# A change to a kernel

A Trainium2 kernel in raw Bass. Each change is traced through the code before it is run; then its result is given, and at the end why.

## The inputs

From the reference program:

~~~python
D_MODEL = 1024
BATCH = 1
SEQ = 256
DEPTH = 1
LRU_WIDTH = 1024
LRU_HEADS = 16
LRU_HEAD_DIM = LRU_WIDTH // LRU_HEADS
LRU_CONV = 4
LRU_C = 8.0
HYENA_WIDTH = 1024
HYENA_ORDER = 2
HYENA_CONV = 3
FILTER_EMB = 33
FILTER_BANDS = (FILTER_EMB - 1) // 2
FILTER_HIDDEN = 64
DECAY_FAST = 0.3
DECAY_SLOW = 1.5
DECAY_TARGET = 1e-2
N_BRANCHES = 2
IN_COLS = 2 * LRU_WIDTH + (HYENA_ORDER + 1) * HYENA_WIDTH + N_BRANCHES * D_MODEL
N_EXPERTS = 16
CAPACITY_FACTOR = 2
D_FF_EXPERT = 2 * D_MODEL
EPS = 1e-6
DEPTH_2 = 2
CHUNK = 64
N_MEM = 256
HEAD_DIM = 64
A_HEADS = 6
A_WIDTH = A_HEADS * HEAD_DIM
A_DECAY_LORA = 32
A_ICLR_LORA = 32
A_VRES_LORA = 32
A_GATE_LORA = 64
A_GN_EPS = 64e-5
A_PROJ = 3 * A_WIDTH + A_DECAY_LORA + A_ICLR_LORA + A_GATE_LORA
B_HEADS = 6
B_WIDTH = B_HEADS * HEAD_DIM
B_PREV_CHUNKS = 8
B_BAND = (B_PREV_CHUNKS + 1) * CHUNK
REL_MAX = 256
N_REL = CHUNK - 1 + REL_MAX + 1
C_GROUPS = 4
C_GROUP_DIM = 64
C_WIDTH = C_GROUPS * C_GROUP_DIM
X_HEADS = 4
def setup_inputs(seed=0):
    out = dict(first_inputs(seed))
    for name, value in second_inputs(seed + 1).items():
        if name != "x":
            out[name + "_2"] = value
    return out
def setup_inputs(seed=0):
    import zlib
    import numpy as np
    out = dict(_drawn_inputs(seed))
    spreads = {}
    factors = {'g_mix': 3.905,
     'lru_b_r': 8.0,
     'lru_b_i': 8.0,
     'conv_b_b': 8.0,
     'filt_b1': 5.806,
     'filt_b2': 2.816,
     'filt_freq': 8.0,
     'g_ffn': 3.399,
     'g_final': 4.459,
     'a_k_k_2': 8.0,
     'a_gn_b_2': 6.207,
     'b_q_gain_2': 5.756,
     'b_k_gain_2': 5.164,
     'norm_cross_2': 4.269,
     'norm_mem_2': 2.908,
     'x_q_gain_2': 4.378,
     'x_k_gain_2': 4.433}
    for name, (base, spread) in spreads.items():
        noise = np.random.default_rng([zlib.crc32(name.encode()), seed]).standard_normal(out[name].shape)
        drawn = base * np.exp(spread * noise) if base else spread * noise
        out[name] = __import__('jax').numpy.asarray(drawn.astype(out[name].dtype))
    for name, factor in factors.items():
        out[name] = (out[name] * factor).astype(out[name].dtype)
    return out
~~~

## The kernel

This version passes the check below. Parts that the changes do not touch are left out, as marked.

~~~python
import math
from contextlib import ExitStack
import numpy as np
import concourse.bass as bass
from concourse import mybir
F32 = mybir.dt.float32
F32R = mybir.dt.float32r
ALU = mybir.AluOpType
ACT = mybir.ActivationFunctionType
AXX = mybir.AxisListType.X
P = 128
T = 256
TT = T // P
D = 1024
KD = D // P
SLOT = 2048
RING = 4
ERING = 16
# ... lines 19 to 24 left out
FSTEPS = FF // 256
AW = 384
HP = AW // P
# ... lines 28 to 33 stand in the diff
def param_columns():
    cols, at = {}, 0
    sizes = [("g_mix", 8), ("conv_a_w", 32), ("conv_a_b", 8), ("lru_b_r", 16), ("lru_b_i", 16),
# ... lines 37 to 50 left out
    cols, at = {}, 0
# ... lines 52 to 95 left out
    tt = np.linspace(0.0, 1.0, T, dtype=f4)[:, None]
# ... lines 97 to 102 left out
def stream_plan():
    plan = []
    for part, first, count in (("a_x", 0, 4), ("hy_v", 8, 4), ("hy_x1", 12, 4), ("hy_x2", 16, 4),
                               ("a_gate", 4, 4), ("gates", 20, 8)):
        plan += [(part, i, "w_in", first + i) for i in range(count)]
    for part in ("w_a_out", "w_b_out", "w_o"):
        plan += [(part, i, part, i) for i in range(4)]
    moe = len(plan)
    after = []
# ... lines 112 to 126 left out
class Banks:
    def __init__(self, plan, banks, sems):
        self.banks, self.sems, self.reader, self.count, self.at = banks, sems, [], [], {}
        seen = {"act": 0, "dve": 0, None: 0}
        for g, (key, reader) in enumerate(plan):
# ... lines 132 to 136 left out
    def bank(self, key):
        return self.banks[self.at[key] % 4]
    def was_read(self, eng, key):
        g = self.at[key]
        eng.wait_ge(self.sems[self.reader[g]], self.count[g])
    def claim(self, pe, key):
        g = self.at[key]
        assert g == self.next, (key, g, self.next)
        self.next += 1
        if g >= 4 and self.reader[g - 4]:
            pe.wait_ge(self.sems[self.reader[g - 4]], self.count[g - 4])
        return self.banks[g % 4]
def dense_plan():
    plan = []
    for part, count, reader in (("a_x", 4, "dve"), ("hy_v", 4, "dve"), ("hy_x1", 4, "dve"), ("hy_x2", 4, "dve"),
                                ("a_gate", 4, "act"), ("gates", 8, "act"),
                                ("w_a_out", 4, "dve"), ("w_b_out", 4, "dve"), ("w_o", 4, "dve")):
        plan += [((part, i), reader) for i in range(count)]
    plan += [(("moe", i), None) for i in range(4)]
    def ffn(l, which):
        for f in range(FSTEPS):
            plan.append(((which, l, "gate", f), "dve"))
# ... lines 159 to 166 stand in the diff
def small_plan():
    plan = []
    def add(reader, *key):
        plan.append((key, reader))
    add("act", "norm", "g_mix")
    for part in ("v", "x1"):
# ... lines 173 to 197 left out
    for tt in range(TT):
# ... lines 199 to 203 left out
    for l in range(LAYERS):
# ... lines 205 to 224 left out
                add("act", "lora", l, kind, i)
        if l:
# ... lines 227 to 249 stand in the diff
        add("act", "norm", f"norm_cross{l}")
        add("act", "xnorm", l, "q", 0)
# ... lines 252 to 262 left out
def program(nc, A, out):
    ctx = ExitStack()
    with ctx:
# ... lines 266 to 272 left out
        def S(name):
            if name not in sems:
                sems[name] = ctx.enter_context(nc.semaphore(name))
            return sems[name]
        PCOL, npc = param_columns()
        CCOL, ncc = constant_columns()
        par = sb("par", [P, npc])
        con = sb("con", [P, ncc])
        ring = [sb(f"ring{i}", [P, SLOT]) for i in range(RING)]
        x = sb("x", [P, KD, T])
        sq = sb("sq", [P, KD, T])
# ... lines 284 to 292 left out
        scr, halves = shared("scr", SCR, [("halves", [P, 2 * KD * T])])
        ctx.enter_context(nc.sbuf_tensor("scr_rest", [P, SCR - 2 * KD * T], F32))
        psd = [ctx.enter_context(nc.psum_tensor(f"psd{i}", [P, 512], F32)) for i in range(4)]
        psx = [ctx.enter_context(nc.psum_tensor(f"psx{i}", [P, 512], F32)) for i in range(4)]
        def at(kib, *shape, parts=P):
            n = math.prod(shape)
            v = scr[0:parts, int(kib * 256):int(kib * 256) + n]
            assert kib * 256 + n <= SCR
            names = " ".join("abcd"[:len(shape)])
            return v if len(shape) == 1 else v.rearrange(
                f"p ({names}) -> p {names}", **{k: s for k, s in zip("abcd", shape)})
        def pc(name, i=0, lo=0, hi=P):
            return par[lo:hi, PCOL[name] + i:PCOL[name] + i + 1]
        def cst(name, n):
            return con[:, CCOL[name]:CCOL[name] + n]
        ident, ones, bones = cst("ident", P), cst("ones", P), cst("bones", P)
        eps_col = con[:, CCOL["eps"]:CCOL["eps"] + 1]
        gneps_col = con[:, CCOL["gneps"]:CCOL["gneps"] + 1]
        plan, MOE, after = stream_plan()
# ... lines 312 to 328 left out
        DB = Banks(dense_plan(), psd, d_read)
        XB = Banks(small_plan(), psx, x_read)
# ... lines 331 to 335 left out
        def x_ready(eng, *key):
            eng.wait_ge(x_done, XB.at[key] + 1)
            return XB.bank(key)
# ... lines 339 to 359 left out
        def tri(bank, n=P):
            return bank[:, 0:HP * n].rearrange("p (q n) -> p q n", q=HP)
# ... lines 362 to 365 left out
        def x_made(eng, part, l, i):
            if part == "g_final":
                eng.wait_ge(h_ready, 4 * NORMS.index(part) + i + 1)
# ... lines 369 to 372 left out
        def hx_at(kib, *shape):
            n = math.prod(shape)
            names = " ".join("abcd"[:len(shape)])
            return hx[:, int(kib * 256):int(kib * 256) + n].rearrange(
                f"p ({names}) -> p {names}", **{k: s for k, s in zip("abcd", shape)})
# ... lines 378 to 393 left out
        mem_n, kv_w = (x, sq), at(32, SLOT)
# ... lines 395 to 397 left out
        fa_hi, fa_lo = (halves[:, i * 1024:(i + 1) * 1024].rearrange("p (f i t) -> p f i t", f=2, i=2) for i in (2, 3))
        ycat, pb, ts = at(0, 8, T), at(8, NPB, T), at(29, 10, T)
# ... lines 400 to 416 stand in the diff
        probT = at(81, 6, 3, P)
        up, wa, wb = at(45, 2, 16 + T), at(48, 2, 16 + T), at(51, 2, 16 + T)
# ... lines 419 to 431 left out
        def _(pe):
            act_halves = (h_hi, h_lo)
            def done(ins):
                ins.then_inc(x_done, 1)
# ... lines 436 to 446 left out
            def norm(g, first=0, last=4):
                q = NORMS.index(g)
                b = XB.bank(("norm", g)) if first else XB.claim(pe, ("norm", g))
                if g in SUMMED:
                    pe.wait_ge(squares_summed, SUMMED.index(g) + 1)
# ... lines 452 to 455 left out
                for k in range(2 * first, 2 * last):
                    if k % 2 == 0:
                        pe.wait_ge(sq_ready, 4 * q + k // 2 + 1)
                    mm = pe.matmul(b[:, 0:T], ones, squares_of.get(g, sq)[:, k, :], start=(k == 0), stop=(k == KD - 1),
                                   skip_group_check=True)
# ... lines 461 to 468 left out
            def dense(key, rhs=act_halves, g=None, ready=None):
# ... lines 470 to 474 left out
                for m, k in tiles:
                    if g is not None and m == 0 and k % 2 == 0:
                        pe.wait_ge(h_ready, 4 * NORMS.index(g) + k // 2 + 1)
# ... lines 478 to 662 left out
            def expert(pair, e, keys):
# ... lines 664 to 683 left out
                mm.then_inc(S("turned"), 1)
# ... lines 685 to 729 left out
            for l in range(LAYERS):
# ... lines 731 to 806 left out
                if l:
# ... lines 808 to 810 left out
                    done(mm)
                    XB.was_read(pe, ("vdown", l))
                    for i in range(2):
                        b = m2(XB.claim(pe, ("vup", l, i)))
                        for m in range(2 if i == 0 else 1):
                            c = (2 * i + m) * P
# ... lines 817 to 834 stand in the diff
                                w(p)
                            b = XB.claim(pe, (name, l, tt, p))
                            for q in range(HP):
                                for r in rows:
                                    mm = pe.matmul(tri(b, n)[r, q, :], MATS[lhs][p][r, q, :], rhs(p, q)[r, :],
                                                   start=True, stop=True)
                            done(mm)
                    def mat(name):
                        return lambda p, q: MATS[name][p][:, q, :]
                    def pair(name, lhs, rhs, n=64):
                        b = [XB.claim(pe, (name, l, tt, p)) for p in range(2)]
                        for q in range(HP):
                            for i in range(P // n):
                                for p in range(2):
                                    o, part = slice(n * i, n * i + n), slice(tt * P + n * i, tt * P + n * i + n)
                                    mm = pe.matmul(tri(b[p], n)[o, q, :], lhs[rows[p], q, part], rhs[rows[p], q, part],
                                                   start=True, stop=True)
                                    if (q, i) == (HP - 1, P // n - 1):
                                        done(mm)
                    def after(*names):
# ... lines 855 to 929 stand in the diff
                            mm = pe.matmul(b[:, m, :], bones, src[:, 2 * i + m, :], start=True, stop=True)
                        done(mm)
                pe.wait_ge(S("mix_cat"), l + 1)
                for i in range(4):
                    dense((("mix_out", l), i))
# ... lines 935 to 975 left out
        def _(act):
            def read(ins):
                ins.then_inc(x_read["act"], 1)
            def copy(o, i):
                return act.activation(o, i, ACT.Copy)
            def cut_weights(j, n):
                act.wait_ge(land[n % RING], 16 * (j // RING + 1))
                words = KD * P if n in half_slot else SLOT
                for half in range(2):
                    c = slice(half * words // 2, (half + 1) * words // 2)
                    act.activation(w_hi[j % 2][:, c], ring[n % RING][:, c], ACT.Copy).then_inc(hi_cut, 1)
            cutter = Cutter(act, cut_weights)
            pieces = [0]
            def cut_act(src, hi, ready=None):
# ... lines 990 to 994 left out
                copy(hi, src).then_inc(S("act_hi_cut"), 1)
# ... lines 996 to 1002 left out
            def norm(g, part=None, l=None, src=None, hi=h_hi, each=None, between=None, before_cut=None, mid=None):
                q = NORMS.index(g)
                src = x if src is None else src
# ... lines 1006 to 1022 left out
            def scaled_hi(g, i, hi):
# ... lines 1024 to 1027 left out
                ins.then_inc(S("act_hi_cut"), 1)
# ... lines 1029 to 1054 left out
            act.activation(tiny[:, 16:32], tiny[:, 0:16], ACT.Exp, scale=-1.0).then_inc(S("lam_exp"), 1)
# ... lines 1056 to 1102 left out
            for i in range(2):
                cut_ahead(cutter, ("w_a_out", 2 * i))
                act.wait_ge(S("filt_red"), i + 1)
                act.activation(sq[0:64, 1 + i, :], sq[0:64, 1 + i, :], ACT.Sin).then_inc(S("filt_sin"), 1)
# ... lines 1107 to 1133 left out
            def expert(pair, e, keys):
# ... lines 1135 to 1137 left out
                    act.wait_ge(S("turned"), 2 * pair + e + 1)
                    copy(actT[:, :, :], psd[0][:, :].rearrange("p (b n) -> p b n", b=4)).then_inc(S("actT"), 1)
# ... lines 1140 to 1143 left out
                    copy(kv_st, psd[0][:, :]).then_inc(S("kv_read"), 1)
                    act.wait_ge(slots_done, PAIR * pair + first + ESLOTS)
                    copy(ye[:, 0, :], psd[2][:, :]).then_inc(S("ye_ready"), 1)
                    if keys:
                        act.wait_ge(S("k_summed"), 2 * pair + e + 1)
                        act.activation(k_rs, psd[1][:, 0:T], ACT.Sqrt, bias=eps_col,
                                       scale=1.0 / 256).then_inc(S("k_root"), 1)
# ... lines 1151 to 1160 left out
            for l in range(LAYERS):
# ... lines 1162 to 1170 left out
                for i in range(11):
# ... lines 1172 to 1176 left out
                    if i == 8:
                        b = x_ready(act, "qk_norm", l, 0)
                        read(act.activation(rq, b[:, 0:12], ACT.Sqrt, bias=eps_col, scale=1.0 / 64))
                        for n in range(2):
                            b = m2(x_ready(act, "qk_norm", l, 1 + n))
                            read(act.activation(rs3[:, 2 * n:2 + n, :], b[:, 0:2 - n, :], ACT.Sqrt, bias=eps_col,
                                                scale=1.0 / 64))
# ... lines 1184 to 1200 left out
                for m in range(2):
                    ins = act.activation(ycat[:, 6 + m, :], b[:, m, :], ACT.Copy, scale=pc(f"c_pool_scale{l}", m))
                read(ins)
                act.wait_ge(S("kk_raw"), l + 1)
                act.activation(sq[:, 0:3, :], kk, ACT.Square).then_inc(S("kk_sq"), 1)
# ... lines 1206 to 1210 left out
                for kind, (dst, bias) in enumerate(((rt, "a_w0"), (aa, "a_a0"), (gg, None))):
                    for i in range(2):
                        b = m2(x_ready(act, "lora", l, kind, i))
                        for m in range(2 if i == 0 else 1):
                            j = 2 * i + m
                            ins = copy(dst[:, j, :], b[:, m, :]) if bias is None else act.activation(
                                dst[:, j, :], b[:, m, :], ACT.Sigmoid, bias=pc(f"{bias}{l}", j))
                        read(ins)
                if l:
                    b = x_ready(act, "vdown", l)
                    read(copy(vtmp, b[0:32, 0:T]))
                    for i in range(2):
                        b = m2(x_ready(act, "vup", l, i))
                        for m in range(2 if i == 0 else 1):
                            j = 2 * i + m
                            ins = act.activation(yy[:, j, :], b[:, m, :], ACT.Sigmoid, bias=pc("a_v0", j))
                        read(ins)
                act.wait_ge(S("decays"), l + 1)
                rate = math.exp(-0.5)
# ... lines 1230 to 1245 stand in the diff
                            b = x_ready(act, name, l, tt, p)
                            if name == "BV":
                                ab_p = ab[:, :, :].rearrange("p (q h) n -> p q h n", h=2)
# ... lines 1249 to 1254 stand in the diff
                for i in range(2):
                    b, m = m2(x_ready(act, "var", l, i)), 2 - i
                    read(act.activation(al[:, 2 * i:2 * i + m, :], b[:, 0:m, :], ACT.Sqrt, bias=gneps_col,
                                        scale=1.0 / 64))
                cut_acts(ycat, h_hi, (0, 1))
                cut_ahead(cutter, (("mix_out", l), 0))
# ... lines 1261 to 1284 left out
        def _(dve):
            def read(ins):
                ins.then_inc(x_read["dve"], 1)
            def dread(ins):
                ins.then_inc(d_read["dve"], 1)
            def tt_(o, a, b, op):
                return dve.tensor_tensor(o, a, b, op)
# ... lines 1292 to 1304 left out
            def low(src, hi, lo, i, flag):
                two = slice(2 * i, 2 * i + 2)
                cut_act(src[:, two, :], hi[:, two, :], lo[:, two, :]).then_inc(S(flag), 1)
            def cut_acts(src, flag=None, pieces_=range(4)):
# ... lines 1309 to 1312 left out
                if flag:
                    dve.drain().then_inc(S(flag), 1)
            def norm(g, dst=None, src=None, halves_=(h_hi, h_lo), before_cut=None, mid=None):
                src = x if src is None else src
# ... lines 1317 to 1319 left out
                dst = h if dst is None else dst
                if before_cut:
                    before_cut()
                for i in range(5):
                    if i < 4:
                        for k in (2 * i, 2 * i + 1):
                            ins = dve.scalar_tensor_tensor(out=dst[:, k, :], in0=src[:, k, :], scalar=pc(g, k),
                                                           in1=rstd[:, :], op0=ALU.mult, op1=ALU.mult)
                        ins.then_inc(S("act_made") if halves_ else h_ready, 1)
                    if i and halves_:
                        two = slice(2 * i - 2, 2 * i)
                        cut_act(dst[:, two, :], *(v[:, two, :] for v in halves_)).then_inc(h_ready, 1)
                if mid:
                    mid()
            def scaled_low(g, i, hi, lo):
# ... lines 1335 to 1339 left out
                ins.then_inc(h_ready, 1)
# ... lines 1341 to 1546 left out
            for i in range(4):
# ... lines 1548 to 1552 left out
                tt_(gated[:, two, :], gated[:, two, :], sq[:, two, :], ALU.add).then_inc(S("act_made"), 1)
# ... lines 1554 to 1631 left out
            for l in range(LAYERS):
# ... lines 1633 to 1717 left out
                dve.scalar_tensor_tensor(out=al[:, :, :], in0=kk, scalar=-1.0, in1=e3, op0=ALU.mult,
                                         op1=ALU.mult).then_inc(S("rw_scaled"), 1)
                dve.drain()
                dve.wait_ge(S("decay_exp"), 3 * l + 3)
# ... lines 1722 to 1788 stand in the diff
                    read(dve.scalar_tensor_tensor(out=yv, in0=b[:, 0:m, :], scalar=-1.0 / 64, in1=yv,
                                                  op0=ALU.mult, op1=ALU.add))
                dve.drain().then_inc(S("y_mean"), 1)
                for j in range(HP):
                    dve.scalar_tensor_tensor(out=e1[:, j, :], in0=r_[:, j, :], scalar=pc(f"a_r_k{l}", j),
# ... lines 1794 to 1860 left out
        def _(pool):
            def load(dst, src, flag):
                pool.dma_start(dst, src).then_inc(S(flag), 16)
# ... lines 1864 to 1907 left out
            for l in range(LAYERS):
# ... lines 1909 to 1921 left out
                src, start = up, 0
                for step, dst in ((1, wa), (2, wb), (4, wa), (8, wb)):
# ... lines 1924 to 1927 left out
                    r = slice(64 * half, 64 * half + 64)
                    inv_n = con[r, CCOL["invcnt"] + tile * T:CCOL["invcnt"] + (tile + 1) * T]
                    pool.tensor_tensor(sq[r, 6 + tile, :], dst[r, tile, 16:16 + T], inv_n, ALU.mult)
                    pool.drain()
                    src = dst
# ... lines 1933 to 1940 stand in the diff
                    XB.was_read(pool, ("vup", l, 1))
                    pool.tensor_tensor(vf, vf, v_, ALU.subtract)
                    pool.drain()
                    pool.tensor_tensor(vf, vf, yy, ALU.mult)
                    pool.drain()
                    pool.tensor_tensor(v_, v_, vf, ALU.add)
# ... lines 1947 to 1953 stand in the diff
                for i in range(4):
                    load(xv[:, :, i * 256:(i + 1) * 256], kv[l, 4 + i].rearrange("p (t c) -> p t c", t=TT),
# ... lines 1956 to 1959 left out
        def _(sp):
            def slot(n, src, words=SLOT):
                if n >= RING:
                    sp.wait_ge(lo_cut, 2 * (n - RING + 1))
                sp.dma_start(ring[n % RING][:, 0:words], src).then_inc(land[n % RING], 16)
            sp.dma_start(x[:, :, :], A["xT"].rearrange("(k p) t -> p k t", p=P)).then_inc(S("x_in"), 16)
            sp.dma_start(con[:, :], A["consts"]).then_inc(S("con_in"), 16)
            sp.dma_start(par[:, :], A["params"]).then_inc(S("par_in"), 16)
            for n, (_, _, name, i) in enumerate(plan):
                slot(n, A[name][i])
            def expert_slot(s, pair):
                e8, t = 16 * pair + 8 * (s // ESLOTS), s % ESLOTS
                dst = e_ring[s % ERING]
                if t < 16:
                    src = A["w_gate" if t < 8 else "w_up"][bass.ds(e8 + t % 8, 1), :, :]
                    src = src.rearrange("a p c -> (a p) c")
                else:
                    src = A["w_down"][bass.ds(e8 + t - 16, 1), :, :, :].rearrange("a i p c -> p (a i) c")
                    dst = dst.rearrange("p (i c) -> p i c", i=2)
                sp.dma_start(dst, src).then_inc(e_land[s % ERING], 16)
# ... lines 1980 to 1991 left out
            def kv_slot(l, j):
                sp.dma_start(kv_w, A["x_wkv"][l, bass.ds(j, 1), :, :].rearrange("a p c -> (a p) c")).then_inc(
# ... lines 1994 to 2011 left out
            for m, (_, _, name, (l, i)) in enumerate(after):
# ... lines 2013 to 2017 left out
                src, words = A[name][l, i], SLOT
                dst = ring[n % RING][:, :]
                if name.endswith("_wo") and name.startswith("ffn"):
                    src = src.rearrange("i p c -> p i c")
                    dst = dst.rearrange("p (i c) -> p i c", i=2)
                elif name == "mix_in" and i == 10:
                    src, dst = src[:, 0:KD * P], dst[:, 0:KD * P]
                sp.dma_start(dst, src).then_inc(land[n % RING], 16)
# ... lines 2026 to 2076 left out
        "mix_out": np.stack([tiles(w) for w in a["w_out_2"]]),
# ... lines 2078 to 2084 left out
    for which in ("ffn1", "ffn2"):
# ... lines 2086 to 2089 left out
    A, arrays = {}, {}
    for name, v in feed.items():
        arrays[f"in_{name}"] = np.ascontiguousarray(v)
        A[name] = nc.dram_tensor(f"in_{name}", v.shape, F32, kind="ExternalInput").ap()
# ... lines 2094 to 2097 left out
~~~

## The check

Each version is built for the chip and then run in the instruction-level simulator with its race detector on. The run must end, and the outputs must be finite and agree with the reference within bounds. A version can fail by a data race, a semaphore race, a deadlock, NaN or inf, wrong values, a read of memory that it has not written, or a refusal by the build. The simulator fills memory that was never written with NaN and refuses most reads of bytes that still belong to an earlier tile.

## Change 1, to the kernel above

~~~diff
--- before.py
+++ after.py
@@ -28,6 +28,7 @@
 NPB = 21
 CH = 32
 SUB = 16
+STATES = T // CH - 1
 GN_EPS = 64e-5
 L2 = 1.5 * 2.0 ** 23
 TWO_PI_HI, TWO_PI_LO = 6.28125, 2 * math.pi - 6.28125
@@ -159,8 +160,8 @@
             plan.append(((which, l, "up", f), "dve"))
     for l in range(LAYERS):
         ffn(l, "ffn1")
-        for part, count, reader in (("mix_in", 11, "dve"), ("mix_out", 4, "dve"), ("x_q", 4, "dve"),
-                                    ("x_o", 4, "dve")):
+        for part, count, reader in (("mix_in", 11, "dve"), ("state", STATES, "dve"), ("mix_out", 4, "dve"),
+                                    ("x_q", 4, "dve"), ("x_o", 4, "dve")):
             plan += [(((part, l), i), reader) for i in range(count)]
         ffn(l, "ffn2")
     return plan
@@ -227,23 +228,24 @@
             add("act", "vdown", l)
             for i in range(2):
                 add("act", "vup", l, i)
+        def turned(tt, names):
+            for x in names:
+                add("dve" if x == "b" else "act", "rw_tr", l, tt, x)
+        turned(0, "abkv")
         for tt in range(TT):
-            for x in "abkv":
-                add("dve" if x == "b" else "act", "rw_tr", l, tt, x)
-            for x, r in (("A", "dve"), ("AT", "dve"), ("BT", "dve"), ("CT", "dve"), ("DT", "dve"),
-                         ("P2", "act"), ("P2T", "act"), ("Q2", "dve"), ("P4", "act"), ("P4T", "act"), ("Q4", "dve"),
-                         ("P8", "act"), ("Q8", "dve"), ("TR", "act"), ("X1", "act"), ("Q32", "dve"),
-                         ("BV", "act"), ("WU", "act")):
+            for x, r in (("A", "dve"), ("AT", "dve"), ("P2", "act"), ("P2T", "act"), ("BT", "dve"), ("Q2", "dve"),
+                         ("P4", "act"), ("P4T", "act"), ("CT", "dve"), ("Q4", "dve"), ("P8", "act"), ("DT", "dve"),
+                         ("Q8", "dve"), ("TR", "act"), ("X1", "act"), ("BV", "act"), ("Q32", "dve"), ("WU", "act")):
                 for p in range(2):
                     add(r, x, l, tt, p)
-            for q in range(HP):
-                add("dve", "M", l, tt, q)
-                add("dve", "N", l, tt, q)
-                add("dve", "RY", l, tt, q)
-            for c in range(4):
-                add("dve", "S", l, tt, c)
-            for p in range(2):
-                add("dve", "y", l, tt, p)
+            if tt == 0:
+                turned(1, "a")
+            for c in range(4 - tt):
+                add("dve", "M", l, tt, c)
+            add("dve", "R", l, tt)
+            if tt == 0:
+                turned(1, "bkv")
+            add("act", "Y", l, tt)
         for x, r in (("mean", "dve"), ("var", "act"), ("bonus", "dve")):
             for i in range(2):
                 add(r, x, l, i)
@@ -400,17 +402,16 @@
         al, rt, be, kt = at(39, HP, T), at(42, HP, T), at(45, HP, T), at(48, HP, T)
         rs3 = al
         rq = tiny[:, 52:64]
-        v_tm, ab, bm, km = hx_at(8, TT, AW), hx_at(11, 6, P), at(51, HP, 4, P), at(57, HP, 4, P)
+        v_tm, ab, bm, km = hx_at(8, TT, AW), hx_at(11, 6, P), at(51, HP, P), at(57, HP, P)
         MATS = {n: [at(63 + 1.5 * (2 * i + p), HP, P) for p in range(2)] for i, n in enumerate(
             ("CT", "DT", "WU"))}
         MATS.update({n: [at(72 + 0.75 * (2 * i + p), HP, 64) for p in range(2)] for i, n in enumerate(
             ("A", "AT", "Aoff", "BT", "Q", "P2", "P2T", "P4", "P4T"))})
         e1, e2, e3, kk, aa, gg, yy = (pb[:, 0:3, :], pb[:, 3:6, :], pb[:, 6:9, :], pb[:, 9:12, :],
                                       pb[:, 12:15, :], pb[:, 15:18, :], pb[:, 18:21, :])
-        MT, y0T, RT = hx_at(0, 4, HP, P), hx_at(6, HP, P), hx_at(14, HP, P)
+        MT, RT = hx_at(0, 4, HP, 64), hx_at(14, HP, P)
         sqf = sq[:, :, :].rearrange("p a t -> p (a t)")
-        Np = sqf[:, 0:768].rearrange("p (c q n) -> p c q n", c=4, q=HP)
-        Xs = sqf[:, 768:768 + 960].rearrange("p (c q n) -> p c q n", c=5, q=HP)
+        Xs = sqf[:, 704:704 + STATES * 192].rearrange("p (c q n) -> p c q n", c=STATES, q=HP)
         lora_up = at(91, AW)
         lo = ts[:, 9, :]
         rbias, prob = at(63, 6, 384), at(72, 6, 384)
@@ -817,18 +818,36 @@
                             mm = pe.matmul(b[:, m, :], vup[:, c:c + P], vtmp, start=True, stop=True)
                         done(mm)
                 rows = [slice(64 * p, 64 * p + 64) for p in range(2)]
+                def turned(tt, names):
+                    for x_ in names:
+                        src = {"a": al, "b": be, "k": kt, "v": ts[:, 6:9, :]}[x_]
+                        if tt == 0 and x_ == "v":
+                            pe.wait_ge(S("v_made"), l + 1)
+                        elif tt == 0:
+                            pe.wait_ge(S("rw_scaled"), 4 * l + "abk".index(x_) + 1)
+                        b = XB.claim(pe, ("rw_tr", l, tt, x_))
+                        for q in range(HP):
+                            mm = pe.transpose(tri(b)[:, q, :], src[:, q, tt * P:(tt + 1) * P], ident)
+                        done(mm)
+                def state_step(g):
+                    DB.was_read(pe, (("state", l), g - 1))
+                    b = tri(DB.bank((("state", l), g)), 64)
+                    for q in range(HP):
+                        for p in range(2):
+                            mm = pe.matmul(b[rows[p], q, :], MT[rows[p], g % 4, q, :], Xs[rows[p], g - 1, q, :],
+                                           start=False, stop=(q == HP - 1), skip_group_check=True)
+                    mm.then_inc(S("state_sum"), 1)
+                def from_state(b, g):
+                    DB.was_read(pe, (("state", l), g - 1))
+                    c = g % 4
+                    for q in range(HP):
+                        for p in range(2):
+                            mm = pe.matmul(tri(b)[rows[p], q, c * CH:(c + 1) * CH], Xs[rows[p], g - 1, q, :],
+                                           RT[rows[p], q, c * CH:(c + 1) * CH], start=False, stop=(c == 3),
+                                           skip_group_check=True)
+                    return mm
+                turned(0, "abkv")
                 for tt in range(TT):
-                    tok = slice(tt * P, (tt + 1) * P)
-                    for xk_, src in (("a", al), ("b", be), ("k", kt), ("v", ts[:, 6:9, :])):
-                        if tt == 0:
-                            if xk_ == "v":
-                                pe.wait_ge(S("v_made"), l + 1)
-                            else:
-                                pe.wait_ge(S("rw_scaled"), 4 * l + "abk".index(xk_) + 1)
-                        b = XB.claim(pe, ("rw_tr", l, tt, xk_))
-                        for q in range(HP):
-                            mm = pe.transpose(tri(b)[:, q, :], src[:, q, tok], ident)
-                        done(mm)
                     def mats(name, lhs, rhs, n=64, wait=()):
                         for p in range(2):
                             for w in wait:
@@ -855,75 +874,102 @@
                         return [lambda p, x=x_: XB.was_read(pe, (x, l, tt, p)) for x_ in names]
                     pair("A", al, be)
                     pair("AT", be, al)
-                    pair("BT", kt, al)
-                    pe.wait_ge(S("rw_scaled"), 4 * l + 4)
-                    pair("CT", be, rt, P)
-                    pair("DT", kt, rt, P)
                     mats("P2", "AT", mat("A"), wait=after("A", "AT"))
                     mats("P2T", "A", mat("AT"))
+                    pair("BT", kt, al)
                     mats("Q2", "P2", mat("Q"), wait=after("P2"))
                     mats("P4", "P2T", mat("P2"), wait=after("P2T"))
                     mats("P4T", "P2", mat("P2T"))
+                    if tt == 0:
+                        pe.wait_ge(S("rw_scaled"), 4 * l + 4)
+                    pair("CT", be, rt, P)
                     mats("Q4", "P4", mat("Q"), wait=after("P4", "Q2"))
                     mats("P8", "P4T", mat("P4"), wait=after("P4T"))
+                    pair("DT", kt, rt, P)
                     mats("Q8", "P2", mat("Q"), wait=after("P8", "Q4"))
                     mats("TR", "Q", lambda p, q: cst("ident64", 64), wait=after("Q8"))
                     mats("X1", "Aoff", mat("Q"))
+                    XB.was_read(pe, ("rw_tr", l, tt, "v"))
+                    mats("BV", "BT", lambda p, q: v_tm[:, tt, (2 * q + p) * 64:(2 * q + p) * 64 + 64],
+                         wait=after("BT"))
                     mats("Q32", "P2T", mat("P4"), wait=after("TR", "X1"))
-                    XB.was_read(pe, ("rw_tr", l, tt, "v"))
-                    mats("BV", "BT", lambda p, q: v_tm[:, tt, (2 * q + p) * 64:(2 * q + p) * 64 + 64])
                     mats("WU", "Q", lambda p, q: ab[:, 2 * q + p, :], n=P, wait=after("Q32", "BV"))
+                    if tt == 0:
+                        turned(1, "a")
+                    wu = MATS["WU"]
+                    vh = [[v_tm[:, tt, (2 * q + p) * 64:(2 * q + p) * 64 + 64] for p in range(2)] for q in range(HP)]
+                    chunk = [slice(CH * c, CH * c + CH) for c in range(4)]
                     for w in after("WU"):
                         w(0)
                         w(1)
                     XB.was_read(pe, ("rw_tr", l, tt, "b"))
+                    b = [XB.claim(pe, ("M", l, tt, c)) for c in range(4 - tt)]
+                    for q in range(HP):
+                        for p in range(2):
+                            for c in range(4 - tt):
+                                mm = pe.matmul(tri(b[c], 64)[rows[p], q, :], wu[p][chunk[c], q, 0:64],
+                                               bm[chunk[c], q, rows[p]], start=True, stop=True)
+                                if (q, p) == (HP - 1, 1):
+                                    done(mm)
                     XB.was_read(pe, ("rw_tr", l, tt, "k"))
+                    b = [tri(DB.claim(pe, (("state", l), 4 * tt + c)), 64) for c in range(4 - tt)]
                     for q in range(HP):
-                        wu = [MATS["WU"][p][:, q, :] for p in range(2)]
-                        b = XB.claim(pe, ("M", l, tt, q))
                         for p in range(2):
-                            mm = pe.matmul(b[rows[p], 0:T], wu[p][:, 0:64], bm[:, q, :, rows[p]],
+                            for c in range(4 - tt):
+                                pe.matmul(b[c][rows[p], q, :], bm[chunk[c], q, rows[p]], wu[p][chunk[c], q, 64:128],
+                                          start=(q == 0), stop=False, skip_group_check=True)
+                            for c in range(4 - tt):
+                                mm = pe.matmul(b[c][rows[p], q, :], km[chunk[c], q, rows[p]], vh[q][p][chunk[c], :],
+                                               start=False, stop=(tt + c == 0 and q == HP - 1), skip_group_check=True)
+                                if (tt, c, q, p) == (0, 0, HP - 1, 1):
+                                    mm.then_inc(S("state_sum"), 1)
+                    for w in after("CT"):
+                        w(0)
+                        w(1)
+                    b = tri(XB.claim(pe, ("R", l, tt)))
+                    for q in range(HP):
+                        for p in range(2):
+                            mm = pe.matmul(b[rows[p], q, :], wu[p][:, q, 0:64], MATS["CT"][p][:, q, :],
                                            start=True, stop=True)
+                    done(mm)
+                    def from_chunks():
+                        for w in after("DT"):
+                            w(0)
+                            w(1)
+                        b = XB.claim(pe, ("Y", l, tt))
+                        for q in range(HP):
+                            for p in range(2):
+                                pe.matmul(tri(b)[rows[p], q, :], wu[p][:, q, 64:128], MATS["CT"][p][:, q, :],
+                                          start=(q == 0), stop=False, skip_group_check=True)
+                            for p in range(2):
+                                pe.matmul(tri(b)[rows[p], q, :], vh[q][p], MATS["DT"][p][:, q, :], start=False,
+                                          stop=False, skip_group_check=True)
+                        return b
+                    for c in range(4 - tt):
+                        XB.was_read(pe, ("M", l, tt, c))
+                    if tt == 0:
+                        for g, name in ((1, "b"), (2, "k"), (3, "v")):
+                            turned(1, name)
+                            state_step(g)
+                        b = from_chunks()
+                        XB.was_read(pe, ("R", l, 0))
+                        for g in (1, 2, 3):
+                            mm = from_state(b, g)
                         done(mm)
-                        b = XB.claim(pe, ("N", l, tt, q))
-                        vh = [v_tm[:, tt, (2 * q + p) * 64:(2 * q + p) * 64 + 64] for p in range(2)]
-                        for c in range(4):
-                            o = [b[rows[p], c * 64:c * 64 + 64] for p in range(2)]
-                            for p in range(2):
-                                pe.matmul(o[p], bm[:, q, c, rows[p]], wu[p][:, 64:128], start=True, stop=False)
-                            for p in range(2):
-                                mm = pe.matmul(o[p], km[:, q, c, rows[p]], vh[p], start=False, stop=True)
-                        done(mm)
-                        b = XB.claim(pe, ("RY", l, tt, q))
-                        for p in range(2):
-                            pe.matmul(b[rows[p], 0:P], wu[p][:, 0:64], MATS["CT"][p][:, q, :], start=True, stop=True)
-                        for p in range(2):
-                            pe.matmul(b[rows[p], P:T], wu[p][:, 64:128], MATS["CT"][p][:, q, :],
-                                      start=True, stop=False)
-                        for p in range(2):
-                            mm = pe.matmul(b[rows[p], P:T], vh[p], MATS["DT"][p][:, q, :], start=False, stop=True)
-                        done(mm)
-                    for c in range(4):
-                        if c == 0:
-                            pe.wait_ge(S("state0"), 2 * l + tt + 1)
-                            XB.was_read(pe, ("RY", l, tt, HP - 1))
-                        else:
-                            XB.was_read(pe, ("S", l, tt, c - 1))
-                        b = XB.claim(pe, ("S", l, tt, c))
-                        for q in range(HP):
-                            mm = pe.matmul(tri(b, 64)[:, q, :], MT[:, c, q, :], Xs[:, c, q, :], start=True, stop=True)
-                        done(mm)
-                    b = [XB.claim(pe, ("y", l, tt, p)) for p in range(2)]
-                    for q in range(HP):
-                        for c in range(4):
-                            for p in range(2):
-                                mm = pe.matmul(tri(b[p])[rows[p], q, c * CH:(c + 1) * CH], Xs[rows[p], c, q, :],
-                                               RT[rows[p], q, c * CH:(c + 1) * CH], start=True, stop=True)
-                                if (q, c) == (HP - 1, 3):
-                                    done(mm)
-                for name, src, flag in (("mean", yy, "y_ready"), ("var", sq[:, 0:3, :], "yc_sq"),
+                    else:
+                        state_step(4)
+                        b = from_chunks()
+                        XB.was_read(pe, ("R", l, 1))
+                        from_state(b, 4)
+                        for g in (5, 6):
+                            state_step(g)
+                            from_state(b, g)
+                        done(from_state(b, 7))
+                XB.was_read(pe, ("Y", l, 1))
+                for name, src, flag in (("mean", yy, None), ("var", sq[:, 0:3, :], "yc_sq"),
                                         ("bonus", e1, "rk_ready")):
-                    pe.wait_ge(S(flag), l + 1)
+                    if flag:
+                        pe.wait_ge(S(flag), l + 1)
                     for i in range(2):
                         b = m2(XB.claim(pe, (name, l, i)))
                         for m in range(2 if i == 0 else 1):
@@ -1230,16 +1276,20 @@
                 act.activation(e3, be[:, :, :], ACT.Exp, scale=-rate).then_inc(S("decay_exp"), 1)
                 act.activation(e2, kt[:, :, :], ACT.Exp, scale=rate).then_inc(S("decay_exp"), 1)
                 act.activation(e1, kt[:, :, :], ACT.Exp, scale=-rate).then_inc(S("decay_exp"), 1)
+                def turned(tt, x_):
+                    b = x_ready(act, "rw_tr", l, tt, x_)
+                    if x_ == "a":
+                        read(copy(ab[:, :, 0:64], tri(b).rearrange("p q (h n) -> p (q h) n", h=2)))
+                    elif x_ == "k":
+                        read(copy(km[:, :, :], tri(b)))
+                    else:
+                        read(copy(v_tm[:, tt, :], b[:, 0:AW]))
+                def from_chunks(tt):
+                    b = x_ready(act, "Y", l, tt)
+                    read(copy(yy[:, :, tt * P:(tt + 1) * P], tri(b)))
+                for x_ in "akv":
+                    turned(0, x_)
                 for tt in range(TT):
-                    b = tri(x_ready(act, "rw_tr", l, tt, "a"))
-                    read(copy(ab[:, :, 0:64], b.rearrange("p q (h n) -> p (q h) n", h=2)))
-                    b = tri(x_ready(act, "rw_tr", l, tt, "k"))
-                    for c in range(4):
-                        ins = act.activation(km[:, :, c, :], b, ACT.Copy,
-                                             scale=con[:, CCOL["chunk"] + c:CCOL["chunk"] + c + 1])
-                    read(ins)
-                    b = x_ready(act, "rw_tr", l, tt, "v")
-                    read(copy(v_tm[:, tt, :], b[:, 0:AW]))
                     for name, dst in (("P2", "P2"), ("P2T", "P2T"), ("P4", "P4"), ("P4T", "P4T"), ("P8", "P2"),
                                       ("TR", "P2T"), ("X1", "P4"), ("BV", None), ("WU", "WU")):
                         for p in range(2):
@@ -1249,6 +1299,10 @@
                                 read(copy(ab_p[:, :, p, 64:128], tri(b, 64)))
                             else:
                                 read(copy(MATS[dst][p][:, :, :], tri(b, P if name == "WU" else 64)))
+                    if tt == 0:
+                        for x_ in "akv":
+                            turned(1, x_)
+                    from_chunks(tt)
                 act.wait_ge(S("y_mean"), l + 1)
                 act.activation(sq[:, 0:3, :], yy, ACT.Square).then_inc(S("yc_sq"), 1)
                 cut_acts(ycat, h_hi, (2, 3))
@@ -1722,67 +1776,49 @@
                 for dst, a_, b_ in ((be, aa, e2), (kt, k_, e2), (rt, r_, e1)):
                     tt_(dst[:, :, :], a_, b_, ALU.mult).then_inc(S("rw_scaled"), 1)
                 rows = [slice(64 * p, 64 * p + 64) for p in range(2)]
+                def mask(name, n=64):
+                    return cst(name, n).unsqueeze(1).broadcast_to([P, HP, n])
+                def masked(tt, name, n=64):
+                    for p in range(2):
+                        b = tri(x_ready(dve, name, l, tt, p), n)
+                        for dst, mk in {"A": (("Aoff", "off32"), ("A", "low16")), "AT": (("AT", "up16"),),
+                                        "BT": (("BT", "up32"),), "CT": (("CT", "upi32"),),
+                                        "DT": (("DT", "upi32"),)}[name]:
+                            ins = tt_(MATS[dst][p], b, mask(mk, n), ALU.mult)
+                        read(ins)
+                def add_to_q(tt, name):
+                    dve.drain()
+                    for p in range(2):
+                        b = tri(x_ready(dve, name, l, tt, p), 64)
+                        read(tt_(MATS["Q"][p], b, MATS["Q"][p], ALU.add))
+                def state(g):
+                    dve.wait_ge(S("state_sum"), STATES * l + g + 1)
+                    b = tri(DB.bank((("state", l), g)), 64)
+                    end = (g + 1) * CH - 1
+                    dread(tt_(Xs[:, g, :, :], b, e1[:, :, end:end + 1].broadcast_to([P, HP, 64]), ALU.mult))
                 for tt in range(TT):
                     tok = slice(tt * P, (tt + 1) * P)
                     b = tri(x_ready(dve, "rw_tr", l, tt, "b"))
-                    for c in range(4):
-                        ins = dve.tensor_scalar(bm[:, :, c, :], b, con[:, CCOL["chunk"] + c:CCOL["chunk"] + c + 1],
-                                                None, ALU.mult)
-                    read(ins)
-                    def mask(name, n=64):
-                        return cst(name, n).unsqueeze(1).broadcast_to([P, HP, n])
-                    for name, kinds in (("A", (("Aoff", "off32"), ("A", "low16"))), ("AT", (("AT", "up16"),)),
-                                        ("BT", (("BT", "up32"),)), ("CT", (("CT", "upi32"),)),
-                                        ("DT", (("DT", "upi32"),))):
-                        for p in range(2):
-                            n = P if name in ("CT", "DT") else 64
-                            b = tri(x_ready(dve, name, l, tt, p), n)
-                            if name == "BT" and p == 0:
-                                dve.drain()
-                                for pp in range(2):
-                                    tt_(MATS["Q"][pp], MATS["AT"][pp], mask("ident64"), ALU.add)
-                            for dst, mk in kinds:
-                                ins = tt_(MATS[dst][p], b, mask(mk, n), ALU.mult)
-                            read(ins)
-                    for name in ("Q2", "Q4", "Q8", "Q32"):
-                        dve.drain()
-                        for p in range(2):
-                            b = tri(x_ready(dve, name, l, tt, p), 64)
-                            read(tt_(MATS["Q"][p], b, MATS["Q"][p], ALU.add))
-                    if tt == 0:
-                        dve.wait_ge(S("mt_zero"), l + 1)
-                    for q in range(HP):
-                        b = x_ready(dve, "M", l, tt, q)
-                        for p in range(2):
-                            ins = tt_(MT[rows[p], :, q, rows[p]],
-                                      b[rows[p], 0:T].rearrange("p (c n) -> p c n", c=4),
-                                      ident[rows[p], rows[p]].unsqueeze(1).broadcast_to([64, 4, 64]), ALU.add)
-                        read(ins)
-                        ends = e1[:, q, tt * P + CH - 1:(tt + 1) * P:CH]
-                        b = x_ready(dve, "N", l, tt, q)
-                        read(tt_(Np[:, :, q, :], b[:, 0:T].rearrange("p (c n) -> p c n", c=4),
-                                 ends.unsqueeze(2).broadcast_to([P, 4, 64]), ALU.mult))
-                        b = x_ready(dve, "RY", l, tt, q)
-                        tt_(RT[:, q, :], b[:, 0:P], rt[:, q, tok], ALU.add)
-                        read(dve.tensor_copy(y0T[:, q, :], b[:, P:T]))
-                    if tt == 0:
-                        dve.memset(Xs[:, 0, :, :], 0.0)
-                    else:
-                        dve.tensor_copy(Xs[:, 0, :, :], Xs[:, 4, :, :])
-                    dve.drain().then_inc(S("state0"), 1)
-                    for c in range(4):
-                        b = tri(x_ready(dve, "S", l, tt, c), 64)
-                        for q in range(HP):
-                            end = tt * P + (c + 1) * CH - 1
-                            ins = dve.scalar_tensor_tensor(out=Xs[:, c + 1, q, :], in0=b[:, q, :],
-                                                           scalar=e1[:, q, end:end + 1], in1=Np[:, c, q, :],
-                                                           op0=ALU.mult, op1=ALU.add)
-                        read(ins)
+                    read(dve.tensor_copy(bm[:, :, :], b))
+                    masked(tt, "A")
+                    masked(tt, "AT")
+                    dve.drain()
                     for p in range(2):
-                        b = tri(x_ready(dve, "y", l, tt, p))
-                        read(tt_(yy[rows[p], :, tok], b[rows[p], :, :], y0T[rows[p], :, :], ALU.add))
-                    dve.drain()
-                dve.drain().then_inc(S("y_ready"), 1)
+                        tt_(MATS["Q"][p], MATS["AT"][p], mask("ident64"), ALU.add)
+                    masked(tt, "BT")
+                    add_to_q(tt, "Q2")
+                    masked(tt, "CT", P)
+                    add_to_q(tt, "Q4")
+                    masked(tt, "DT", P)
+                    add_to_q(tt, "Q8")
+                    add_to_q(tt, "Q32")
+                    for c in range(4 - tt):
+                        b = tri(x_ready(dve, "M", l, tt, c), 64)
+                        read(tt_(MT[:, c, :, :], b, mask("ident64"), ALU.add))
+                    b = tri(x_ready(dve, "R", l, tt))
+                    read(tt_(RT[:, :, :], b, rt[:, :, tok], ALU.add))
+                    for g in range(4 * tt, min(4 * tt + 4, STATES)):
+                        state(g)
                 for i in range(2):
                     b, m = m2(x_ready(dve, "mean", l, i)), 2 - i
                     yv = yy[:, 2 * i:2 * i + m, :]
@@ -1933,8 +1969,6 @@
                 pool.drain()
                 pool.tensor_tensor(up[:, :, 16:16 + T], sq[:, 6:8, :], up[:, :, 16:16 + T], ALU.subtract)
                 pool.drain().then_inc(S("pooled"), 1)
-                pool.memset(MT, 0.0)
-                pool.drain().then_inc(S("mt_zero"), 1)
                 v_, vf = ts[:, 6:9, :], v_first[:, :, :]
                 pool.wait_ge(S("kk_raw"), l + 1)
                 if l:
@@ -1947,7 +1981,7 @@
                 else:
                     pool.tensor_copy(vf, v_)
                 pool.drain().then_inc(S("v_made"), 1)
-                XB.was_read(pool, ("RY", l, 1, HP - 1))
+                pool.wait_ge(S("state_sum"), STATES * (l + 1))
                 pool.wait_ge(S("kv_stage_free"), 16 + 16 * EXPERTS)
                 load(xk[:, :, :].rearrange("p (i m) t -> p i (m t)", m=2), kv[l, 0:4].rearrange("i p c -> p i c"),
                      f"kv_in{l}")
~~~

### Trace

1. Hunks in diff order.
 - `STATES = T // CH - 1` = 7.
 - `dense_plan` gains seven `state` entries per layer, read by dve.
 - `small_plan` is reordered: P2 and P2T now precede BT, CT and DT. M goes per chunk; N, RY, S and y become R and Y; the tt=1 transposes are split.
 - Views: bm and km lose their chunk axis, MT is `(4, HP, 64)`, and Xs sits at sqf 704.
 - PE: `turned`, `state_step`, `from_state`, new matrix order, K=32 chunk matmuls, semaphore `state_sum`.
 - act: `turned`, `from_chunks`.
 - dve: `masked`, `add_to_q`, `state`. `y_ready` and `state0` go.
 - pool: the MT memset and `mt_zero` go, and the kv wait becomes `state_sum`.

2. Do plan, claims and readers agree? PE claims for tt=0 are A, AT, P2, P2T, BT, Q2, P4, P4T, CT, Q4, P8, DT, Q8, TR, X1, BV, Q32, WU, tr1a, M0..M3, R, tr1b, tr1k, tr1v, Y, which is the plan's order. The dve reads are b, A, AT, BT, Q2, CT, Q4, DT, Q8, Q32, M, R, then b of tt=1: the plan's dve subsequence. The act reads are P2, P2T, P4, P4T, P8, TR, X1, BV, WU, a, k, v, Y: also a match. The counts hold.

3. Dense banks. States 0..3 take four consecutive psd banks, and states 4..6 claim after reads of states 0..2. `mix_out` 0 follows state 3. `state_sum` rises once at `(tt, c, q, p) == (0, 0, HP - 1, 1)`, then once per `state_step(1..6)`: 7 per layer. The dve waits `STATES * l + g + 1`, so 1..7 for l=0 and 8..14 for l=1. Consistent.

4. Written bits in a state bank. q=0 has `start=True` for p=0 (quadrants 0-1) and p=1 (quadrants 2-3). Later q write columns whose bits are clear, so they overwrite, and the km matmul adds. The Trainium skill's PSUM page gives one bit per quadrant and column, with `first_mm` clearing bank × quadrants; no later start touches those quadrants. The same holds for Y, also `start=(q == 0)`. No partial sum is lost.

5. Row tiles. Chunk matmuls of one bank c always use row tile 32c; the four c go to four banks. In `state_step`, p=0 and p=1 are different row tiles in one bank but write partitions 0-63 and 64-127. The measured collision on the PSUM page is per bank × quadrant, so these are disjoint. `state_step(g)` first waits for the dve read of state g-1, behind many other matmuls.

6. M values. Output `[rows[p], q, :]` is wu chunk transposed times bm chunk, 64×64. Adding ident64 gives I + M per head, as the former diagonal blocks were. Since MT no longer has off-diagonal blocks, no zeroing is needed, and every block used is written by `MT[:, c, :, :]`. State 4 uses MT[0] of tt=1, behind `was_read("M", l, 1, c)`. State 0 needs no predecessor.

7. Xs spans 704 + 7·192 = 2048, the end of sq (8·256). Does it hit `sq[:, 6:8, :]`, which pool reads? Pool drains that before `v_made`, PE waits `v_made`, and the dve state writes follow from it. The act Square into sq 0:768 comes after `y_mean`, itself behind the mean matmuls after `was_read("Y", l, 1)`. Ordered.

8. Overwrites of shared buffers. P8 goes to MATS P2, whose readers Q2, P4 and P4T are earlier on PE. TR goes to P2T, read last by P4. X1 goes to P4, read by Q4 and P8 earlier. The tt=1 copies to ab, bm and km follow x_done of transposes issued after the tt=0 matmuls that read them; the tensor engine page says matmuls complete in program order. Closed.

9. Reads of MATS["Q"]. Who writes it first? The dve, after `masked(tt, "AT")`: `dve.drain()`, then `tt_(MATS["Q"][p], MATS["AT"][p], mask("ident64"), ALU.add)` with no increment. The next dve increment on x_read is the BT read. The first PE reader is `mats("Q2", "P2", mat("Q"), wait=after("P2"))`. P2's reader is act, so this wait says nothing of the dve.

10. Does a bank claim supply the missing wait? Number the entries from A: A 0,1; AT 2,3; P2 4,5; P2T 6,7; BT 8,9; Q2 10,11; P4 12,13. `claim` waits for the reader of g-4. Q2 at 10 and 11 waits for P2T (6, 7), reader act. BT at 8 and 9 waits for P2 (4, 5), act. P2T waits for AT (2, 3), dve, but those increments precede the Q writes. P4 at 12 is the first to wait for BT0, and it comes after Q2. `after("BT")` is used only at BV. So the strongest dve count PE has seen before Q2 is AT's second read, which comes before the Q init.

11. Was this closed in the old order? There, A 0,1; AT 2,3; BT 4,5; CT 6,7; DT 8,9; P2 10,11. P2 claimed after CT (6, 7) was read by dve, and the dve wrote Q before reading BT. Q2 was ordered by that claim. Moving P2 and P2T ahead of BT and CT removes the edge.

12. Could act carry it? The act copies of P2 and P2T wait only on x_done, from PE matmuls that waited for A and AT. No act wait on a dve event past AT is printed in this stretch. `rw_scaled` 4l+4 precedes this dve loop and is now waited on after Q2. No path from the Q write to the Q2 read exists, for tt=0 or tt=1. In time, the dve does a drain and two small adds while PE does twelve P2 and P2T products per matrix pair and act copies them, so values may well come out right. The accesses are still unordered.

13. Remaining places. The dve `add_to_q` drains before reading Q. Q4 waits for Q2's read, Q8 for Q4's, TR for Q8's and WU for Q32's: closed. R waits for CT and Y for DT. Whether the pool's kv load overlaps something still read after `state_sum` 7 depends on left-out views.

14. Weighing: bank bits, counts and states trace clean. The one fault is the unordered write of MATS["Q"] by the vector engine against the tensor engine's read in Q2, present on every schedule as a missing edge. The race detector is expected to report it first, at layer 0, tt=0.

Verdict before the run: it fails with a data race (chance of passing: 6 in 100).

### Result

The version failed with a data race.

~~~text
RaceCondition: Single-core race (core 0)
READ(scr) without proper synchronization with prior op WRITE(scr) which is DVE instruction #832, but this READ is only synchronized with DVE instructions through #831.
Prior Instruction I-18410 : DVE TensorTensor out=[dt.float32@scr_set+19968:[[24576, 128], [1, 192]]] in=[dt.float32@scr_set+18816:[[24576, 128], [1, 192]], dt.float32@con_set+640:[[1640, 128], [0, 3], [1, 64]]] op=AluOpType.add 
Current Instruction I-5803 :  PE Matmult wait:S[small_read_act]>=79 out=[dt.float32@psx2_set:[[512, 64], [1, 64]]] in=[dt.float32@scr_set+19968:[[24576, 64], [1, 64]], dt.float32@scr_set+20352:[[24576, 64], [1, 64]]] start_tensor_calc=True stop_tensor_calc=True tile_size=(64, 64) tile_position=(0, 0) 
~~~

## Trying a fix

Steps 9 to 12 found this fault. DVE instruction #832 is the add of the identity that first writes `MATS["Q"]`. The `PE Matmult` is Q2, whose printed wait is only on `small_read_act`. PE is synchronized through #831, before that add. A wait on the BT read covers both writes of Q.

~~~diff
--- before.py
+++ after.py
@@ -878,5 +878,5 @@
                     mats("P2T", "A", mat("AT"))
                     pair("BT", kt, al)
-                    mats("Q2", "P2", mat("Q"), wait=after("P2"))
+                    mats("Q2", "P2", mat("Q"), wait=after("P2", "BT"))
                     mats("P4", "P2T", mat("P2"), wait=after("P2T"))
                     mats("P4T", "P2", mat("P2T"))
~~~

The vector engine increments for BT after both writes of Q, so each Q2 product is ordered behind them in both token tiles. No cycle arises: `pair("BT")` is issued before Q2, and its reads need nothing from Q2. No count, bank or byte changes. The other products on Q wait for its preceding update. The remaining risk is a hidden second fault, in the state banks' partial groups or in left-out views of the pool load. Chance of passing: 80 in 100.

The patched version passed the check.

The run confirms that the patched version passes the check; it was not run on a chip. The patch cures the fault by waiting on an increment that follows both first writes of Q. It is slightly wider than that fault: each Q2 product now also waits for the BT masking of its `p`, so that overlap is given up. The new order of the change stays.

## Why change 1 failed

The deciding rule comes from the Trainium skill's architecture overview: engines run in parallel and are ordered only through semaphores. A wait on one engine's count orders another engine's write only where that first engine had waited for the write before its increment, directly or through a chain of waits on other engines.

The earlier order had P2 claim the banks of CT, whose vector-engine read came after the Q add. The claims of DT, just before, waited on the reads of BT. They carried the edge by accident. A chip could read a stale Q without it; how often is not run.

The trace in hindsight. The trace's forecast was right. Steps 9, 10 and 12 decided it: the Q add carries no increment, the Q2 claims wait for P2T, read by act, and act does not carry the edge. One clause of step 8 is false: P2T is read last by P4T, whose `mat("P2T")` follows P4, and not by P4. P4T is still issued before TR, so the conclusion of step 8 stands. The message names neither layer nor `tt`; layer 0, tt=0 is likely. The pass of the patched version shows that the simulator reports no second fault, neither in the state banks nor at step 13's pool load, which rests on left-out views. The row tiles of step 5 stay unproved for a chip: not run.

To carry over. When products are reordered in a rotating bank plan, list for each buffer written without its own increment which bank claim or read wait ordered its first reader before, and check that some wait before that reader at its new position still follows the write, whether it is a claim, a read wait or a chain through another engine that waited for the write.
